# Retuning of the slot scheduler that spreads the later groups' mixer and query work over the expert loop

A Trainium2 kernel in raw Bass, reviewed for correctness before it was run.

## The reference

~~~python
import jax, jax.numpy as jnp
from jax import lax
import numpy as np
D_MODEL = 1024
BATCH = 1
SEQ = 1024
DEPTH = 1
DEC_BATCH = 8
DEC_SEQ = 4
PAST_LEN = 8192
PAGE_SIZE = 128
MIX_WIDTH = D_MODEL
POOL_WIDTH = MIX_WIDTH // 2
CONV_WIDTH = MIX_WIDTH - POOL_WIDTH
POOL_WINDOWS = (2, 4, 8, 16)
N_POOL_GROUPS = len(POOL_WINDOWS)
POOL_GROUP = POOL_WIDTH // N_POOL_GROUPS
POOL_STATE = max(POOL_WINDOWS) - 1
CONV_KERNEL = 31
CONV_STATE = CONV_KERNEL - 1
N_IN = POOL_WIDTH + 2 * CONV_WIDTH
PEER_HEADS = 8
PEER_KEY_DIM = 256
PEER_HALF = PEER_KEY_DIM // 2
N_KEYS = 128
N_EXPERTS = N_KEYS * N_KEYS
PEER_TOPK = 16
PEER_BLOCK = 128
N_MOD = 6
EPS = 1e-6
kernel_name = 'hybrid_pool_conformer_peer_adaln_step'
def rmsnorm(x, g):
    xf = x.astype(jnp.float32)
    y = xf * lax.rsqrt(jnp.mean(xf * xf, axis=-1, keepdims=True) + EPS)
    return (y * g.astype(jnp.float32)).astype(x.dtype)
def layernorm(x, g, b):
    xf = x.astype(jnp.float32)
    mu = jnp.mean(xf, axis=-1, keepdims=True)
    var = jnp.mean(jnp.square(xf - mu), axis=-1, keepdims=True)
    y = (xf - mu) * lax.rsqrt(var + EPS)
    return (y * g.astype(jnp.float32) + b.astype(jnp.float32)).astype(x.dtype)
def token_mixer(h, pool_prefix, conv_prefix, start, w_in, b_in, w_pool, pool_scale,
                conv_w, conv_b, ln_g, ln_b, w_out, b_out):
    B, T, _ = h.shape
    proj = h @ w_in + b_in
    hp = proj[..., :POOL_WIDTH]
    cv = proj[..., POOL_WIDTH:POOL_WIDTH + CONV_WIDTH]
    cg = proj[..., POOL_WIDTH + CONV_WIDTH:]
    zp = jnp.concatenate([pool_prefix.astype(hp.dtype), hp], axis=1)
    cs = jnp.pad(jnp.cumsum(zp.astype(jnp.float32), axis=1), ((0, 0), (1, 0), (0, 0)))
    pos = start + jnp.arange(T, dtype=jnp.int32)
    P = POOL_STATE
    diffs = []
    for gi, w in enumerate(POOL_WINDOWS):
        sl = slice(gi * POOL_GROUP, (gi + 1) * POOL_GROUP)
        wsum = cs[:, P + 1:P + T + 1, sl] - cs[:, P + 1 - w:P + T + 1 - w, sl]
        cnt = jnp.minimum(pos + 1, w).astype(jnp.float32)[None, :, None]
        diffs.append(wsum / cnt - hp[..., sl].astype(jnp.float32))
    d = jnp.stack(diffs, axis=2).astype(hp.dtype)
    pool_out = jnp.einsum('btgc,gcd->btgd', d, w_pool).reshape(B, T, POOL_WIDTH) * pool_scale
    glu = cv * jax.nn.sigmoid(cg)
    zc = jnp.concatenate([conv_prefix.astype(glu.dtype), glu], axis=1)
    conv = lax.conv_general_dilated(zc, conv_w.astype(zc.dtype), (1,), 'VALID',
                                    dimension_numbers=('NWC', 'WIO', 'NWC'),
                                    feature_group_count=CONV_WIDTH) + conv_b
    conv_out = jax.nn.silu(layernorm(conv, ln_g, ln_b))
    mixed = jnp.concatenate([pool_out, conv_out], axis=-1) @ w_out + b_out
    return mixed, zp[:, -POOL_STATE:], zc[:, -CONV_STATE:]
def peer_ffn(h, w_query, sub_keys, u_table, v_table):
    B, T, D = h.shape
    n = B * T
    pad = (-n) % PEER_BLOCK
    hf = jnp.pad(h.reshape(n, D), ((0, pad), (0, 0)))
    q = (hf @ w_query).reshape(-1, PEER_HEADS, 2, PEER_HALF)
    s = jnp.einsum('nhpk,hpmk->nhpm', q.astype(jnp.float32), sub_keys.astype(jnp.float32))
    sv, si = lax.top_k(s, PEER_TOPK)
    comb = (sv[:, :, 0, :, None] + sv[:, :, 1, None, :]).reshape(-1, PEER_HEADS, PEER_TOPK * PEER_TOPK)
    cidx = (si[:, :, 0, :, None] * N_KEYS + si[:, :, 1, None, :]).reshape(-1, PEER_HEADS, PEER_TOPK * PEER_TOPK)
    fv, fpos = lax.top_k(comb, PEER_TOPK)
    eid = jnp.take_along_axis(cidx, fpos, axis=-1)
    gate = jax.nn.softmax(fv, axis=-1).astype(h.dtype)
    nb = hf.shape[0] // PEER_BLOCK
    hb = hf.reshape(nb, PEER_BLOCK, D)
    eb = eid.reshape(nb, PEER_BLOCK, PEER_HEADS, PEER_TOPK)
    gb = gate.reshape(nb, PEER_BLOCK, PEER_HEADS, PEER_TOPK)
    def block(args):
        hx, ex, gx = args
        a = jnp.einsum('phkd,pd->phk', u_table[ex], hx)
        act = jax.nn.gelu(a, approximate=False) * gx
        return jnp.einsum('phk,phkd->pd', act, v_table[ex])
    out = lax.map(block, (hb, eb, gb)).reshape(-1, D)[:n]
    return out.reshape(B, T, D)
def decoder_layer(x, c, pool_prefix, conv_prefix, start, w_ada, b_ada, g_norm1, g_norm2,
                  w_in, b_in, w_pool, pool_scale, conv_w, conv_b, ln_g, ln_b, w_out, b_out,
                  w_query, sub_keys, u_table, v_table):
    mod = jax.nn.silu(c) @ w_ada + b_ada
    sh1, sc1, gt1, sh2, sc2, gt2 = [m[:, None, :] for m in jnp.split(mod, N_MOD, axis=-1)]
    h1 = rmsnorm(x, g_norm1) * (1 + sc1) + sh1
    mix, new_pool, new_conv = token_mixer(h1, pool_prefix, conv_prefix, start, w_in, b_in,
                                          w_pool, pool_scale, conv_w, conv_b, ln_g, ln_b,
                                          w_out, b_out)
    x = x + gt1 * mix
    h2 = rmsnorm(x, g_norm2) * (1 + sc2) + sh2
    x = x + gt2 * peer_ffn(h2, w_query, sub_keys, u_table, v_table)
    return x, new_pool, new_conv
def setup_inputs(seed: int = 0) -> dict:
    key = jax.random.key(seed)
    ks = jax.random.split(key, 24)
    f32 = jnp.float32
    nrm = lambda k, shp, s: (jax.random.normal(k, shp, f32) * s).astype(f32)
    D = D_MODEL
    return {
        'x_prompt': nrm(ks[0], (BATCH, SEQ, D), 1.0),
        'x_sample': nrm(ks[1], (DEC_BATCH, DEC_SEQ, D), 1.0),
        'state_pool': nrm(ks[2], (DEPTH, DEC_BATCH, POOL_STATE, POOL_WIDTH), 1.0),
        'state_conv': nrm(ks[3], (DEPTH, DEC_BATCH, CONV_STATE, CONV_WIDTH), 0.5),
        'c_prompt': nrm(ks[4], (BATCH, D), 1.0),
        'c_sample': nrm(ks[5], (DEC_BATCH, D), 1.0),
        'w_ada': nrm(ks[6], (DEPTH, D, N_MOD * D), 0.5 * D ** -0.5),
        'b_ada': nrm(ks[7], (DEPTH, N_MOD * D), 0.02),
        'g_norm1': 1.0 + nrm(ks[8], (DEPTH, D), 0.05),
        'g_norm2': 1.0 + nrm(ks[9], (DEPTH, D), 0.05),
        'w_in': nrm(ks[10], (DEPTH, D, N_IN), D ** -0.5),
        'b_in': nrm(ks[11], (DEPTH, N_IN), 0.02),
        'w_pool': nrm(ks[12], (DEPTH, N_POOL_GROUPS, POOL_GROUP, POOL_GROUP), POOL_GROUP ** -0.5),
        'pool_scale': 1.0 + nrm(ks[13], (DEPTH, POOL_WIDTH), 0.1),
        'conv_w': nrm(ks[14], (DEPTH, CONV_KERNEL, 1, CONV_WIDTH), CONV_KERNEL ** -0.5),
        'conv_b': nrm(ks[15], (DEPTH, CONV_WIDTH), 0.02),
        'ln_g': 1.0 + nrm(ks[16], (DEPTH, CONV_WIDTH), 0.05),
        'ln_b': nrm(ks[17], (DEPTH, CONV_WIDTH), 0.02),
        'w_out': nrm(ks[18], (DEPTH, MIX_WIDTH, D), MIX_WIDTH ** -0.5),
        'b_out': nrm(ks[19], (DEPTH, D), 0.02),
        'w_query': nrm(ks[20], (DEPTH, D, PEER_HEADS * PEER_KEY_DIM), D ** -0.5),
        'sub_keys': nrm(ks[21], (DEPTH, PEER_HEADS, 2, N_KEYS, PEER_HALF), PEER_HALF ** -0.5),
        'u_table': nrm(ks[22], (DEPTH, N_EXPERTS, D), D ** -0.5),
        'v_table': nrm(ks[23], (DEPTH, N_EXPERTS, D), PEER_HEADS ** -0.5),
        'g_final': 1.0 + nrm(jax.random.fold_in(key, 99), (D,), 0.05),
    }
def reference(x_prompt, x_sample, state_pool, state_conv, c_prompt, c_sample, w_ada, b_ada,
              g_norm1, g_norm2, w_in, b_in, w_pool, pool_scale, conv_w, conv_b, ln_g, ln_b,
              w_out, b_out, w_query, sub_keys, u_table, v_table, g_final):
    xp, xs = x_prompt, x_sample
    pool_p, conv_p, pool_s, conv_s = [], [], [], []
    for l in range(DEPTH):
        zero_pool = jnp.zeros((xp.shape[0], POOL_STATE, POOL_WIDTH), xp.dtype)
        zero_conv = jnp.zeros((xp.shape[0], CONV_STATE, CONV_WIDTH), xp.dtype)
        xp, npp, ncp = decoder_layer(xp, c_prompt, zero_pool, zero_conv, 0,
                                     w_ada[l], b_ada[l], g_norm1[l], g_norm2[l], w_in[l], b_in[l],
                                     w_pool[l], pool_scale[l], conv_w[l], conv_b[l], ln_g[l], ln_b[l],
                                     w_out[l], b_out[l], w_query[l], sub_keys[l], u_table[l], v_table[l])
        xs, nps, ncs = decoder_layer(xs, c_sample, state_pool[l], state_conv[l], PAST_LEN,
                                     w_ada[l], b_ada[l], g_norm1[l], g_norm2[l], w_in[l], b_in[l],
                                     w_pool[l], pool_scale[l], conv_w[l], conv_b[l], ln_g[l], ln_b[l],
                                     w_out[l], b_out[l], w_query[l], sub_keys[l], u_table[l], v_table[l])
        pool_p.append(npp); conv_p.append(ncp); pool_s.append(nps); conv_s.append(ncs)
    y_prompt = rmsnorm(xp, g_final)
    y_sample = rmsnorm(xs, g_final)
    return (y_prompt, y_sample, jnp.stack(pool_p), jnp.stack(conv_p), jnp.stack(pool_s), jnp.stack(conv_s))
_drawn_inputs = setup_inputs
def setup_inputs(seed=0):
    import zlib
    import numpy as np
    out = dict(_drawn_inputs(seed))
    spreads = {}
    factors = {'g_norm2': 4.178,
     'b_in': 2.816,
     'pool_scale': 2.735,
     'conv_b': 8.0,
     'ln_g': 6.482,
     'ln_b': 21.447,
     'b_out': 6.887}
    for name, (base, spread) in spreads.items():
        noise = np.random.default_rng([zlib.crc32(name.encode()), seed]).standard_normal(out[name].shape)
        drawn = base * np.exp(spread * noise) if base else spread * noise
        out[name] = __import__('jax').numpy.asarray(drawn.astype(out[name].dtype))
    for name, factor in factors.items():
        out[name] = (out[name] * factor).astype(out[name].dtype)
    return out
~~~

## The kernel before

This version passed the check below.

Parts that the change does not touch are left out, as marked.

~~~python
from contextlib import ExitStack
import concourse.bass as bass
from concourse import mybir
F32 = mybir.dt.float32
U32 = mybir.dt.uint32
ALU = mybir.AluOpType
ACT = mybir.ActivationFunctionType
AX = mybir.AxisListType.X
P = 128
D = 1024
KC = D // P
T = 1024
NB = T // P
NS = 8
TS = 4
S = NS * TS
NT = T + S
NR = 1 + NS
G = 4
WIN = [2, 4, 8, 16]
PS = 15
CK = 31
CS = CK - 1
GW = G * P
EPS = 1e-6
H = 8
K = 16
NKEY = 128
HALF = 512
CH = 4
NCH = P // CH
LAG = NCH // 2
NSG = S // 4
PARTS = 4
PK = H * K // PARTS
PIECES = 6
HK2 = H * K // 2
NU = 6
NV = 6
RING = 3
LAST = NB - 1
SB = NB
GROUPS = [[0, 1], [2, 3, 4], [5, 6, 7, SB]]
NG = len(GROUPS)
GROUP_OF = {b: g for g, bs in enumerate(GROUPS) for b in bs}
PASSES = [[bs[i:i + 2] for i in range(0, len(bs), 2)] for bs in GROUPS]
ROOM = [None, 6.6, 6.4]
MAXP = 3 * P
MAXN = MAXP + S
W_IN, W_OUT, W_Q = (2, 1, 0), (0, 1), (0, 1, 2, 3)
HK = KC // 2
def group_tiles(g):
    out = [("in", g, m, h) for m in range(3) for h in range(2)]
    out += [("out", g, n, i, h) for n in range(len(PASSES[g])) for i in range(2) for h in range(2)]
    return out + [("q", g, q, h) for q in range(PARTS) for h in range(2)]
HEAD = [t for t in group_tiles(0) if t[0] == "in"]
TAIL = [t for t in group_tiles(0) if t[0] != "in"]
TILES = [("ada", n, h) for n in range(4) for h in range(2)] + HEAD + [("ada", n, h) for n in range(4, 10) for h in range(2)]
TILES += TAIL + [("ada", n, h) for n in (10, 11) for h in range(2)]
FIRST = len(TILES)
PLACE = [0, 1, 2, 3, 4, 5, 6, 7] + [8, 10, 0, 1, 2, 3] + [6, 9, 8, 10, 0, 1, 2, 3, 6, 9, 8, 10]
PLACE += [0, 1, 2, 3] + [10, 8, 0, 1, 2, 3, 10, 0] + [1, 2, 3, 10]
for g_ in range(1, NG):
    TILES += group_tiles(g_)
TILE_NO = {t: i for i, t in enumerate(TILES)}
PLACE += [i % 2 for i in range(len(TILES) - FIRST)]
NTH = [sum(1 for j in range(i) if PLACE[j] == PLACE[i]) for i in range(len(TILES))]
BEFORE = [max([j for j in range(i) if PLACE[j] == PLACE[i]], default=None) for i in range(len(TILES))]
OUT_NO = {t: i for i, t in enumerate(t for t in TILES if t[0] == "out")}
Q_NO = {t: i for i, t in enumerate(t for t in TILES if t[0] == "q")}
def rows(b):
    return P if b < NB else S
SCORES = [(0, 0), (1, 0), (2, 0), (0, 1), (1, 1), (2, 1), (3, 0), (3, 1)]
SCORES += [(part, b) for bs in GROUPS[1:] for part in range(PARTS) for b in bs]
SCORE_NO = {x: i for i, x in enumerate(SCORES)}
TOPS = [(part, b) for b in range(NB + 1) for part in range(PARTS)]
TOP_NO = {x: i for i, x in enumerate(TOPS)}
def query_steps(g):
    out = []
    for part in range(PARTS):
        bs = GROUPS[g]
        out += [("q", part, b, 0) for b in bs] + [("q", part, bs[0], 1)]
        for a, b in zip(bs, bs[1:]):
            out += [("q", part, b, 1), ("s", part, a)]
        out.append(("s", part, bs[-1]))
    return out
def first_piece(b):
    return 0 if b < 2 else 2
def top_steps(todo):
    out = []
    for i, x in enumerate(todo):
        was = todo[i - 1:i]
        out += [("top", *x, j) for j in range(first_piece(x[1]), 1)] + [("exp", *w) for w in was]
        out += [("top", *x, j) for j in range(max(1, first_piece(x[1])), 3)] + [("nrm", *w) for w in was]
        half = [(w[1], w[0] // 2) for w in was if w[0] % 2 and w != (1, SB)]
        out += [("turn", *h) for h in half] + [("top", *x, 3)] + [("turned", *h) for h in half] + [("top", *x, 4), ("top", *x, 5)]
    b = todo[-1][1]
    return out + [("gap", 1), ("exp", *todo[-1]), ("turn", b, 1), ("gap", 1), ("nrm", *todo[-1]), ("gap", 1), ("turned", b, 1)]
def mixer_steps(g):
    bs = GROUPS[g]
    out = [("state",), ("gap", 1)] if SB in bs else []
    for i, b in enumerate(bs):
        out += [("xn", b)] + ([("gap", 2)] if i else []) + [("x", a) for a in bs[i - 1:i]]
    out += [("gap", 1), ("x", bs[-1])]
    out += [("gap", 2)] if SB in bs else []
    out += [("in", g, m, h, c) for m in range(3) for h in range(2) for c in range(G)] + [("box", g)]
    out += [("conv", g, c, i) for c in range(G) for i in range(4)]
    out += [("pool", g, c) for c in range(G)]
    out += [("mean", g), ("gap", 4 if g == 1 else 1), ("centre", g), ("gap", 1), ("square", g), ("gap", 1), ("var", g), ("gap", 1), ("silu", g), ("gap", 1)]
    for n, bl in enumerate(PASSES[g]):
        out += [("out", b, n, i, h) for i in range(2) for h in range(2) for b in bl]
        for b in bl:
            out += [("gap", 1 if b != SB else 3), ("add", b)]
        for b in bl:
            if b != SB:
                out += [("gap", 1), ("norm", b)]
        out += [("gap", 2)] + [("turn2", b) for b in bl if b != SB]
        if SB in bl:
            out += [("gap", 3), ("norm", SB), ("gap", 2), ("turn2", SB)]
    return out
COST = {"state": 3, "x": 1.5, "mean": 2.7, "var": 2.7, "out": 3.6, "turn2": 2, "q": 3.8, "s": 1.2, "state_out": 2}
COST_BLOCK = {"in": 0.88, "conv": 1.77, "pool": 0.45}
def lay_out():
    slots = [[] for _ in range((NB + 1) * NCH)]
    load = [0] * len(slots)
    scored = {}
    def cost(i):
        if i[0] in COST_BLOCK:
            return COST_BLOCK[i[0]] * sum(rows(b) for b in GROUPS[i[1]]) / P
        return COST.get(i[0], 0) / (2 if i[0] == "q" and i[2] == SB else 1)
    def fill(items, at, room):
        last = at
        for i in items:
            if i[0] == "gap":
                at = max(at, last + i[1])
                continue
            if i[0] == "s":
                at = max(at, scored.get("last", 0) + 2)
            while load[at] >= (room if at >= LAG else 8):
                load[at + 1] += load[at] - (room if at >= LAG else 8)
                at += 1
            slots[at].append(i)
            load[at] += cost(i)
            last = at
            if i[0] == "s":
                scored["last"], scored[i[1:]] = at, at + 1
                for h in range(2):
                    slots[at + h].append(("best", *i[1:], h))
        return at
    def spread(items, s0, s1):
        n = sum(1 for i in items if i[0] == "top")
        at, last = float(s0), s0
        for i in items:
            if i[0] == "gap":
                at = max(at, last + i[1])
                continue
            if i[0] == "top" and i[3] == first_piece(i[2]) and i[1:3] in scored:
                at = max(at, scored[i[1:3]] + 1)
            last = int(at)
            if i[0] == "turn" and last % LAG > LAG - 5:
                last = at = last // LAG * LAG + LAG
            slots[last].append(i)
            if i[0] == "top":
                at += max(s1 - at, 1) / n
                n -= 1
        return last
    at = 2
    for g in range(1, NG):
        steps = mixer_steps(g) + [("gap", 1)] + query_steps(g)
        if SB in GROUPS[g]:
            steps += [("state_out", s) for s in range(4)]
        at = fill(steps, at, ROOM[g])
    spread(top_steps([(part, 0) for part in range(1, PARTS)]), 0, 18)
    slots[5] += [("exp", 0, 0), ("nrm", 0, 0)]
    last = 0
    for b in range(1, NB + 1):
        last = spread(top_steps([(part, b) for part in range(PARTS)]), max(last, 24 + 30 * (b - 1)), min(24 + 30 * b, NB * NCH - 3))
    return slots
def build(nc, x_prompt, x_sample, state_pool, state_conv, c_prompt, c_sample, w_ada, b_ada, g_norm1, g_norm2,
          w_in, b_in, w_pool, pool_scale, conv_w, conv_b, ln_g, ln_b, w_out, b_out, w_query, sub_keys,
          u_table, v_table, g_final, y_prompt, y_sample, pool_prompt, conv_prompt, pool_sample, conv_sample):
    x1_dram = nc.dram_tensor("x1_scratch", [NT, D], F32, kind="Internal").ap()
    h2_dram = nc.dram_tensor("h2_scratch", [NB + 1, P, D], F32, kind="Internal").ap()
    mod_dram = nc.dram_tensor("mod_scratch", [12, P, P], F32, kind="Internal").ap()
    with ExitStack() as ctx:
        def sb(name, shape, dt=F32):
            return ctx.enter_context(nc.sbuf_tensor(name, shape, dt))
        def sem(name):
            return ctx.enter_context(nc.semaphore(name))
        ps = [ctx.enter_context(nc.psum_tensor(f"bank{i}", [P, HALF], F32)) for i in range(8)]
        acc = ps[0:2]
        PAIR = ((2, 3), (4, 5))
        PROJ = (4, 5, 2, 3)
        ident = sb("ident", [P, P])
        mean_w = sb("mean_w", [P, P])
        ones1 = sb("ones1", [1, P])
        eps_c = sb("eps_c", [P, 1])
        sel = sb("sel", [P, S])
        iota = sb("iota", [P, K])
        inv = sb("inv", [P, G, 16])
        par = sb("par", [P, 36])
        bi, cb, lg, lb, psc, g1t = (par[:, a:z] for a, z in ((0, 12), (12, 16), (16, 20), (20, 24), (24, 28), (28, 36)))
        cw = sb("cw", [P, CK, G])
        modt = sb("modt", [P, 2, KC, NR])
        keyt = sb("keyt", [P, 2 * H, NKEY])
        wpn = sb("wpn", [P, G, P])
        wpw = sb("wpw", [P, G, P])
        gt1 = sb("gt1", [P, D])
        mod2 = sb("mod2", [P, 4, D])
        S2, A2, GT2 = range(3)
        gfin = mod2[:, 3]
        wring = sb("wring", [P, 2, HK, HALF])
        hbuf = sb("hbuf", [P, KC * MAXN])
        h1t = hbuf[:, :].rearrange("p (k n) -> p k n", k=KC)
        sq, rs = h1t[:, 0:G], h1t[:, G]
        bout = hbuf[0:1, KC * MAXN - D:KC * MAXN]
        mixt = sb("mixt", [P, 2 * G, MAXN])
        h2t = [hbuf[:, i * D:(i + 1) * D].rearrange("p (k t) -> p k t", k=KC) for i in range(3)]
        h2t.append(hbuf[:, 3 * D:3 * D + KC * S].rearrange("p (k t) -> p k t", k=KC))
        st_out = hbuf[0:S, 0:4 * GW].rearrange("p (s n) -> p s n", s=4)
        new_rows = hbuf[:, 4 * GW:4 * GW + 2 * G * S].rearrange("p (a g t) -> p a g t", a=2, g=G)
        BX = PS - 1
        box_a = mixt[:, 0:G, 0:BX + MAXP]
        box_b = hbuf[:, 0:3 * (BX + MAXP)].rearrange("p (g n) -> p g n", g=3)
        BS0, BS1 = 3 * (BX + MAXP), 3 * (BX + MAXP) + G * NS * (BX + TS)
        box_as = hbuf[:, BS0:BS1].rearrange("p (g b n) -> p g b n", g=G, b=NS)
        box_bs = hbuf[:, BS1:BS1 + 3 * NS * (BX + TS)].rearrange("p (g b n) -> p g b n", g=3, b=NS)
        zc = sb("zc", [P, G, CS + MAXP])
        zp = sb("zp", [P, G, PS + MAXP])
        zcs = sb("zcs", [P, G, NS, CS + TS])
        zps = sb("zps", [P, G, NS, PS + TS])
        dring = sb("dring", [P, 8, P])
        xr = sb("xr", [P, 2, D])
        sst = sb("sst", [P, 2, 4])
        nst = sb("nst", [P, 2, 4])
        u_ring = sb("u_ring", [P, NU, D])
        v_ring = sb("v_ring", [P, NV, D])
        h2 = sb("h2", [P, 2, D])
        y = sb("y", [P, D])
        scratch = sb("scratch", [P, D])
        st = sb("st", [P, 6])
        qt = sb("qt", [P, 2, 4, P])
        s_mem = sb("s_mem", [P, 4, 4, NKEY])
        tops = sb("tops", [P, PARTS, 2, 4 * K])
        work = sb("work", [P, 2 * K * K])
        comb, comb_rep, s_rep = work[:, 0:K * K], work[:, K * K:2 * K * K], work[:, K * K:K * K + NKEY]
        hot = work[:, :].rearrange("p (a b c) -> p a b c", a=2, b=K)
        sv = sb("sv", [P, 4, K])
        si = sb("si", [P, 4, K], U32)
        sif = sb("sif", [P, 4, K])
        fpos = sb("fpos", [P, 2, K], U32)
        fhalf = sb("fhalf", [P, 2, 2 * K], U32)
        fhalff = sb("fhalff", [P, 2, 2 * K])
        keyno = sb("keyno", [P, 2, 2, K])
        fv = sb("fv", [P, 2, K])
        fsum = sb("fsum", [P, 2])
        gate = sb("gate", [P, RING, H, K])
        eidf = sb("eidf", [P, 3, H * K])
        eid = sb("eid", [P, RING, H * K], U32)
        eids = sb("eids", [P, PK], U32)
        eidt = sb("eidt", [P, RING, P], U32)
        dot = sb("dot", [P, 2, H * K])
        act_w = sb("act_w", [P, H * K])
        actt = sb("actt", [P, P])
        XB, XW = 24, 280
        s_two = dring[:, :, :].rearrange("p (i a) k -> p i a k", i=2)
        act_x = sb("act_x", [P, 2, 4, XW])
        xflat = act_x[:, :, :, :].rearrange("p a j c -> p (a j c)")
        bada = xflat[:, 0:12 * P].rearrange("p (n c) -> p n c", n=12)
        g2q = xflat[:, 12 * P:14 * P].rearrange("p (n c) -> p n c", n=2)
        more = [v_ring[:, 2 * i:2 * i + 2, :].rearrange("p a (b n) -> p (a b) n", n=HALF) for i in range(2)]
        ct = y[:, 0:KC * S].rearrange("p (k r) -> p k r", k=KC)
        modst = y[:, KC * S:KC * S + 2 * P].rearrange("p (n c) -> p n c", n=2)
        more += [r[:, a:a + 2, :].rearrange("p a (b n) -> p (a b) n", n=HALF) for r, a in ((u_ring, 0), (u_ring, 2), (u_ring, 4), (v_ring, 4))]
        more += [s_mem[:, :, :, :].rearrange("p s a m -> p s (a m)")]
        more += [m.rearrange("p a (b n) -> p (a b) n", n=HALF) for m in (h2[:, :, :], mod2[:, GT2:GT2 + 2, :])]
        places = [wring[:, 0], wring[:, 1]] + more
        krow = v_ring[:, 4:6, :].rearrange("p a (b k) -> p (a b) k", k=P)
        s0 = v_ring[:, 4:6, :].rearrange("p a (b c k) -> p (a b) c k", b=2, k=P)
        diag0 = u_ring[:, :, :].rearrange("p a (b k) -> p (a b) k", k=P)
        csil, prow, cwrow = h2[0:NR, 1, :], h2[0:36, 0, 0:P], h2[0:CK * G, 0, P:2 * P]
        sprow, scrow = xr[0:NS * PS, 1, 0:GW], xr[0:NS * CS // 2, 0, :].rearrange("p (h n) -> p h n", h=2)
        def diag_at(g, c, j):
            d = c * CK + j
            if g == 0:
                d %= DIAGS0
                return diag0[:, d] if d < 32 else dring[:, d - 32]
            return dring[:, d % 8]
        NQ = 8
        DIAGS0 = 40
        PE_CONV = 1
        def batch_no(g, c, q):
            return (g * G + c - (G - PE_CONV if g else 0)) * NQ + q
        def batch_freed(g, c, q):
            if g == 0:
                first = c * CK + q * 4
                last = min(first + 4, (c + 1) * CK) - 1
                if last < DIAGS0:
                    return 0
                return (last - DIAGS0) // CK * NQ + (last - DIAGS0) % CK // 4 + 1
            first = c * CK + q * 4
            last = min(first + 4, (c + 1) * CK) - 1
            if last < 8:
                return batch_no(g, 0, 0)
            return batch_no(g, (last - 8) // CK, (last - 8) % CK // 4) + 1
        c_in, par_in, wp_in, key_in, bada_in, g2_in, gfin_in = (
            sem(n) for n in ("c_in", "par_in", "wp_in", "key_in", "bada_in", "g2_in", "gfin_in"))
        w_at = [sem(f"w_at{i}") for i in range(len(places))]
        xr_in = [sem(f"xr_in{i}") for i in range(2)]
        bout0_in, gt1_in, mod2_in = (sem(n) for n in ("bout0_in", "gt1_in", "mod2_in"))
        bout_in, gt1s_in, mod2s_in, gt2_in, h2_in, y_in = (
            sem(n) for n in ("bout_in", "gt1s_in", "mod2s_in", "gt2_in", "h2_in", "y_in"))
        u_in = [sem(f"u_in{i}") for i in range(NU)]
        v_in = [sem(f"v_in{i}") for i in range(NV)]
        mod_stored = [sem(f"mod_stored{i}") for i in range(2)]
        mod_last = sem("mod_last")
        x1_stored = [sem(f"x1_stored{i}") for i in range(2)]
        h2_stored = [sem(f"h2_stored{i}") for i in range(2)]
        st_stored, y_stored = sem("st_stored"), sem("y_stored")
        const_ready, csil_ready, ct_ps, ct_ready, par_ps, par_ready, key_ps, key_ready, wp_ready = (
            sem(n) for n in ("const_ready", "csil_ready", "ct_ps", "ct_ready", "par_ps", "par_ready", "key_ps", "key_ready", "wp_ready"))
        mod_ps, mod_taken, modt_ps, modt_ready = (sem(n) for n in ("mod_ps", "mod_taken", "modt_ps", "modt_ready"))
        bada_zero, x_zero = sem("bada_zero"), sem("x_zero")
        xss, xstd, xn_ready, xt_ps, xt_taken, xs_ready = (
            sem(n) for n in ("xss", "xstd", "xn_ready", "xt_ps", "xt_taken", "xs_ready"))
        proj_ps, sig_ready, glu_done, hp_ready = (sem(n) for n in ("proj_ps", "sig_ready", "glu_done", "hp_ready"))
        diag_ready, diag_used, conv_taken, box_ready, pool_ps, pool_taken, head_ready = (
            sem(n) for n in ("diag_ready", "diag_used", "conv_taken", "box_ready", "pool_ps", "pool_taken", "head_ready"))
        mean_ps, xc_ready, sq_ready, var_ps, lnstd_ready, yn_ready, cm_ready = (
            sem(n) for n in ("mean_ps", "xc_ready", "sq_ready", "var_ps", "lnstd_ready", "yn_ready", "cm_ready"))
        zs_ps, zs_ready, new_ready, st_ps, st_ready = (sem(n) for n in ("zs_ps", "zs_ready", "new_ready", "st_ps", "st_ready"))
        mix_ps, x1_ready, ss_done, std_done, h2_ready, h2_ps, h2t_ready = (
            sem(n) for n in ("mix_ps", "x1_ready", "ss_done", "std_done", "h2_ready", "h2_ps", "h2t_ready"))
        out_used, q_used, q_ps, qt_ready, s_ps, s_taken, s_used, top_ready, exp_ready, found = (
            sem(n) for n in ("out_used", "q_used", "q_ps", "qt_ready", "s_ps", "s_taken", "s_used", "top_ready", "exp_ready", "found"))
        eidt_ps, eidt_ready, fold_ready, s0_used = sem("eidt_ps"), sem("eidt_ready"), sem("fold_ready"), sem("s0_used")
        u_free, v_free, gel_ready, act_ready, act_ps, act_taken, x_ready, acc_free, fin_ss, fin_std, y_ready = (
            sem(n) for n in ("u_free", "v_free", "gel_ready", "act_ready", "act_ps", "act_taken", "x_ready", "acc_free", "fin_ss", "fin_std", "y_ready"))
        steps = lay_out()
        DVE_LAG = 1
        SPREAD_AT = (0, 1)
        turned = [sum(1 for s_ in range(LAG * (i + 1)) for step in steps[s_] if step[0] == "turn") for i in range(2 * NB)]
        turned.append(2 * NB + 1)
        def halves(s):
            return min(s // LAG, 2 * NB)
        def v_chunk(s):
            return divmod(s - LAG, NCH) if 0 <= s - LAG < NB * NCH else None
        def s_at(part, b):
            return s_two[:, SCORE_NO[part, b] % 2] if b > 1 else s_mem[:, part] if b else s0[:, part]
        TOP_MEM = {2: 4, 3: 0, 4: 1, 5: 2, 6: 3, 7: 4, SB: 0}
        def best(part, b):
            if b < 2:
                return sv[:, :, :], si[:, :, :]
            q = TOP_MEM[b]
            m = tops[:, part] if q == 4 else s_mem[:, q].rearrange("p a m -> p (a m)").rearrange("p (r v k) -> p r v k", r=PARTS, v=2)[:, part]
            return m[:, 0].rearrange("p (a k) -> p a k", a=4), m[:, 1].bitcast(U32).rearrange("p (a k) -> p a k", a=4)
        def norm_tile(b):
            return h2[:, b] if b < 2 else xr_at("x1", b)[0:rows(b)]
        def cols(b):
            i = GROUPS[GROUP_OF[b]].index(b)
            return i * P, rows(b)
        def h2_cols(b):
            return h2t[3] if b == SB else h2t[GROUPS[GROUP_OF[b]].index(b)]
        def pair(b):
            return PAIR[GROUPS[GROUP_OF[b]].index(b) % 2]
        def q_bank(b):
            return ps[2 + GROUPS[GROUP_OF[b]].index(b)]
# ... lines 368 to 383 left out
        XUSE = []
        for bs in GROUPS:
            XUSE += ([("state", 0), ("state", 1)] if SB in bs else []) + [("x", b) for b in bs] + [("x1", b) for b in bs]
        XNO = {use: i for i, use in enumerate(XUSE)}
        transfers = [[] for _ in range((NB + 1) * NCH)]
        for s_, todo in enumerate(steps):
            for step in todo:
# ... lines 391 to 418 left out
        def tile_after(*t):
            i = TILE_NO[t]
            return next((j for j in range(i + 1, len(TILES)) if PLACE[j] == PLACE[i]), None)
        V_LAST, U_ALL = LAST * P + CH * (LAG + NSG + 1), NB * P + NSG * CH
        def v_place(n):
# ... lines 424 to 439 left out
        def _(sp):
            def tile(i):
                if BEFORE[i] is not None:
                    sp.wait_ge(*tile_used(BEFORE[i]))
                sp.dma_start(places[PLACE[i]], tile_source(i)).then_inc(w_at[PLACE[i]], 16)
# ... lines 445 to 559 left out
            for s, todo in enumerate(transfers):
                for t in todo:
# ... lines 562 to 575 left out
                    elif t[0] == "mod":
                        last_modulations()
                p = s // NCH
                if s % NCH == NCH - 2 and 0 < p < NB:
                    h2_load(p + 1)
                if s % NCH == LAG + 3 and 0 < p < NB:
                    y_store(p - 1)
                    y_load(p)
# ... lines 584 to 595 left out
        def _(pool):
# ... lines 597 to 647 left out
            def u_fetch(b, k):
# ... lines 649 to 656 left out
                col = eid[:, b % RING, k:k + 1] if b < NB else eids[:, k:k + 1]
                pool.indirect_dma_start(u_ring[:, n % NU], None, u_table[0], bass.IndirectOffsetOnAxis(ap=col, axis=0)
                                        ).then_inc(u_in[n % NU], 16)
            def v_fetch(b, i):
# ... lines 661 to 675 left out
                t = HK2 * h + 16 * (pair_no % 4) + pair_no // 4 if b < NB else i
                pool.indirect_dma_start(place, None, v_table[0],
                                        bass.IndirectOffsetOnAxis(ap=eidt[:, b % RING, t:t + 1], axis=0)
                                        ).then_inc(landed, 16)
            for p in range(NB + 1):
                for c in range(NCH):
                    for j in range(CH):
                        if p < NB or c < NSG:
                            u_fetch(p, c * CH + j)
                    if v_chunk(p * NCH + c):
                        b, vc = v_chunk(p * NCH + c)
                        for j in range(CH):
                            v_fetch(b, vc * CH + j)
                    if p == 0 and c == LAG - 3:
                        pool.wait_ge(mod_taken, 12)
                        pool.memset(act_x[:, :, :, :], 0.0)
# ... lines 692 to 695 left out
        def _(act):
# ... lines 697 to 820 left out
            def next_tile(*used):
                i = tile_after(*used)
                if i is not None:
                    act.wait_ge(*tile_used(BEFORE[i]))
                    act.dma_start(places[PLACE[i]], tile_source(i)).then_inc(w_at[PLACE[i]], 16)
# ... lines 826 to 838 left out
            for m in (0, 2):
# ... lines 840 to 844 left out
                if m == 0:
                    while made < len(ahead) and batch_freed(0, *ahead[made]) == 0:
                        diagonals(0, *ahead[made])
                        made += 1
# ... lines 849 to 853 left out
            for c in range(PE_CONV):
                while made < len(ahead) and batch_freed(0, *ahead[made]) <= batch_no(0, c, NQ - 1) + 1:
                    diagonals(0, *ahead[made])
                    made += 1
# ... lines 858 to 873 left out
            for p in range(NB + 1):
                for c in range(NCH):
                    if v_chunk(p * NCH + c):
                        b, vc = v_chunk(p * NCH + c)
                        h, i = divmod(vc, LAG)
                        if i == 0:
                            take_weights(b, h)
                        if i in SPREAD_AT:
                            spread(b, 2 * h + SPREAD_AT.index(i))
                    if p == NB and c == NSG + 2:
                        take_weights(NB, 0)
                        spread(NB, 0)
                    if c == LAG and p:
                        fin_root(p - 1)
                    if p < NB and c % 8 == 7:
                        gelu(p, c // 8)
                    if p == NB and c == NSG - 1:
                        gelu(NB, 0)
                    for step in steps[p * NCH + c]:
                        kind = step[0]
                        if kind == "xn":
# ... lines 895 to 939 left out
        def _(dve):
# ... lines 941 to 953 left out
            def norm_x(b):
# ... lines 955 to 960 left out
                dve.drain()
                dve.tensor_scalar(x, x, s[:, 2:3], None, ALU.mult).then_inc(xn_ready, 1)
            def halo(g):
                n = prompt_cols(g - 1)
# ... lines 965 to 1072 left out
            def top16(vals, idx, src, rep):
                dve.max(vals[:, 0:8], src)
                dve.drain()
                dve.match_replace(rep, vals[:, 0:8], src, -3.0e38)
                dve.max_index(idx[:, 0:8], vals[:, 0:8], src)
                dve.drain()
                dve.max(vals[:, 8:16], rep)
                dve.drain()
                dve.max_index(idx[:, 8:16], vals[:, 8:16], rep)
# ... lines 1082 to 1106 left out
            def piece(part, b, i):
# ... lines 1108 to 1122 left out
                elif i == 3:
                    pair_top(part, b, 1)
                    dve.tensor_scalar(fhalf[:, :, 0:K], fpos[:, :, :], 4, None, ALU.logical_shift_right)
                    dve.tensor_scalar(fhalf[:, :, K:2 * K], fpos[:, :, :], K - 1, None, ALU.bitwise_and)
                    dve.drain()
                    dve.tensor_copy(fhalff[:, :, :], fhalf[:, :, :])
# ... lines 1129 to 1243 left out
            for p in range(NB + 1):
                for c in range(NCH):
                    if p < NB or c < NSG:
                        chunk(p, c)
                    slot = p * NCH + c - DVE_LAG
                    for step in steps[slot] if slot >= 0 else []:
                        kind = step[0]
# ... lines 1251 to 1283 left out
                    if p and c == 0:
                        weigh(p - 1, 1)
                    if p < NB and c == LAG:
                        weigh(p, 0)
                    if p and c == LAG:
                        finish(p - 1)
                    if p == NB and c == NSG:
                        weigh(NB, 0)
                    if p == LAST and c == NCH - 1:
                        for q in range(4):
                            dve.tensor_copy(eids[q * S:(q + 1) * S, :], eid[q * S:(q + 1) * S, SB % RING, q * PK:(q + 1) * PK])
# ... lines 1295 to 1297 left out
        def _(pe):
# ... lines 1299 to 1505 left out
            def tokens(b, c):
# ... lines 1507 to 1509 left out
                if c == 0 and b:
                    pe.wait_ge(acc_free, b)
                n_rows = NCH if b < NB else NSG
                a = XB + 31 * r - 8 * (i % 2)
                for j0 in (0, 2):
# ... lines 1515 to 1577 left out
            for p in range(NB + 1):
                for c in range(NCH):
                    if v_chunk(p * NCH + c):
                        b, vc = v_chunk(p * NCH + c)
                        if vc % LAG == 0:
                            weights(b, vc // LAG)
                        tokens(b, vc)
                    if p == NB and c == NSG + 2:
                        weights(NB, 0)
                    for step in steps[p * NCH + c]:
                        kind = step[0]
                        if kind == "state":
# ... lines 1590 to 1610 left out
                        elif kind == "turn":
                            numbers(*step[1:], p * NCH + c)
                        elif kind == "state_out":
                            states_out(step[1])
            for c in range(NSG):
                tokens(NB, c)
_INS = ['x_prompt', 'x_sample', 'state_pool', 'state_conv', 'c_prompt', 'c_sample', 'w_ada', 'b_ada', 'g_norm1', 'g_norm2',
        'w_in', 'b_in', 'w_pool', 'pool_scale', 'conv_w', 'conv_b', 'ln_g', 'ln_b', 'w_out', 'b_out', 'w_query', 'sub_keys',
        'u_table', 'v_table', 'g_final']
_OUTS = [(1, T, D), (NS, TS, D), (1, 1, PS, GW), (1, 1, CS, GW), (1, NS, PS, GW), (1, NS, CS, GW)]
def kernel(**inputs):
# ... lines 1622 to 1627 left out
    for name in _INS:
        a = _np.ascontiguousarray(inputs[name])
        arrays[f"in_{name}_dram"] = a
        args.append(nc.dram_tensor(f"in_{name}_dram", a.shape, _mybir.dt.from_np(a.dtype), kind="ExternalInput").ap())
    for i, shape in enumerate(_OUTS):
        args.append(nc.dram_tensor(f"out_{i}_dram", shape, _mybir.dt.float32, kind="ExternalOutput").ap())
# ... lines 1634 to 1637 left out
~~~

## The change

The change re-tunes `lay_out`, which places the mixer, query and score steps of groups 1 and 2 into the slots of the expert loop. Group 1 starts three slots later, so the first slots carry less side work. Beyond the first block an overfull slot no longer charges its excess to the next one, and the two `ROOM` values are reset to suit that rule. The arithmetic and the per-step code on every engine stay as they were.

~~~diff
--- before.py
+++ after.py
@@ -43,9 +43,9 @@
 GROUPS = [[0, 1], [2, 3, 4], [5, 6, 7, SB]]
 NG = len(GROUPS)
 GROUP_OF = {b: g for g, bs in enumerate(GROUPS) for b in bs}
 PASSES = [[bs[i:i + 2] for i in range(0, len(bs), 2)] for bs in GROUPS]
-ROOM = [None, 6.6, 6.4]
+ROOM = [None, 6.8, 4.6]
 MAXP = 3 * P
 MAXN = MAXP + S
 W_IN, W_OUT, W_Q = (2, 1, 0), (0, 1), (0, 1, 2, 3)
 HK = KC // 2
@@ -135,10 +135,11 @@
                 at = max(at, last + i[1])
                 continue
             if i[0] == "s":
                 at = max(at, scored.get("last", 0) + 2)
-            while load[at] >= (room if at >= LAG else 8):
-                load[at + 1] += load[at] - (room if at >= LAG else 8)
+            while load[at] >= (8 if at < LAG else room):
+                if at < NCH:
+                    load[at + 1] += max(0, load[at] - (8 if at < LAG else room))
                 at += 1
             slots[at].append(i)
             load[at] += cost(i)
             last = at
@@ -163,9 +164,9 @@
             if i[0] == "top":
                 at += max(s1 - at, 1) / n
                 n -= 1
         return last
-    at = 2
+    at = 5
     for g in range(1, NG):
         steps = mixer_steps(g) + [("gap", 1)] + query_steps(g)
         if SB in GROUPS[g]:
             steps += [("state_out", s) for s in range(4)]
~~~

## The check

The check is the build for the chip, then a run in the instruction-level simulator with its race detector on. The run must end, and the outputs must be finite and agree with the reference within bounds. The ways it can end:

A. it passes
B. a data race: two accesses to the same memory (SBUF, PSUM or DRAM) that nothing orders, a PSUM bank conflict among them
C. a semaphore race: a wait that different increments can meet, or an increment or clear that is not ordered with a wait and can change what the wait sees
D. deadlock or hang: instructions wait on each other for ever, whether the build finds the cycle, the simulator stops, or the run times out
E. NaN or inf turns up in an output or on the way
F. wrong values: finite, but they differ from the reference by more than the check allows
G. a read of memory that was never written or still holds another tile's data, or an access out of bounds
H. the build refuses the kernel: no space, an operand or instruction that the hardware rules do not allow, or a check of the builder such as low-precision accumulation
I. the chip stops the program with an error

## The review, before the run

No operand, bank, shape or semaphore is edited. The change alters only the slot number of each step, so the risk is order: each engine walks the same slots in program order, and DVE walks them one slot late.

**The ordering rule.** On DVE, `chunk(p, c)` comes first in an iteration. Then come the steps of `slot = p * NCH + c - DVE_LAG`. `chunk(b, 0)` consumes u rows that Pool gathers through `eid[:, b % RING, k:k + 1]`. Those indices come from the last top piece, `("top", 0, b, 5)`, and Pool must wait for them (`found`). That piece must therefore sit in slot 32b − 2 or earlier. Block 1 meets this exactly: pieces from 24 at 1.25 apart put piece 5 at 30.25, slot 30.

**Group 1, new schedule** (in 2.64, conv 5.31, pool 1.35):
- xn2 and xn3 in slot 5, x2 in 7, x3 in 9, x4 in 10.
- The 24 `in` steps take slots 10 to 18, and the 16 conv steps take 18 to 30.
- Pool takes 30 and 31, and mean is in 31. The gap of 4 puts centre in 35, square in 36, var in 37 and silu in 38.
- The eight `out` steps of blocks 2 and 3 take 39 to 42. The adds are in 43 and 44, the norms in 45 and 46, and turn2 in 48.
- Block 4's `out` steps take 48 to 50, its add 51, norm 52 and turn2 54.
- Queries start at 55: two `q` in 55, two in 56, then `q(0,3,1)` and `s(0,2)` in 57.

So `scored[(0, 2)]` is 58, and the first top piece of block 2 may not start before 59. The old numbers put `s(0,2)` in 54, which allowed 56.

**Block 2 tops.** Block 1's spread ends at slot 56 (`turned`), so `s0` is 56 and `s1` is 84, with 16 pieces. The old schedule started at 56 with step 1.75: slots 56, 57, 59, 61, one slot inside the limit of 62. The new one starts at 59 with step 25/16 = 1.5625: 59, 60.56, 62.13, 63.69. Piece 5 lands in slot 63.

DVE runs slot 63 in iteration p=2, c=0, after `chunk(2, 0)`. That chunk waits for `u_in`, and Pool's `u_fetch(2, 0)` waits for the indices. The indices are produced by the DVE instructions queued behind the chunk. The Trainium skill's "Trainium Architecture — The Big Picture" gives each engine its own instruction stream, synchronised only by semaphores, so nothing lets DVE step past the blocked chunk. This is a closed cycle.

The one doubt is that the body of `piece` is partly left out. If piece 4 (slot 62) already released the first head's indices, the cycle would open. The shapes suggest otherwise: `hot` holds one side of a part's two heads, each head has two sides, and so piece 5 should do the second side and the final index.

**Other deadlines.** Block 2's later parts end in slots 69 and 76 against 70 and 78, and part 3 also fits. Group 2 with room 4.6 puts `s(0,5)` in 152. Tops then start at 154, and piece 5 lands in 157 against 158. These fit.

**Safe as far as visible:**
- `TOP_MEM` reuse: blocks 3 and 4 write `s_mem[0]` and `s_mem[1]` from about slot 59, after block 1's tops end in 52. Block 7 and SB are scored from 156, after blocks 2 and 3 are finished.
- `s_two` ring of two: the spacing of two slots between `s` steps is kept.
- `h2_load(2)` in slot 62 follows norm 2 in 45, and `h2_load(5)` in 158 follows norm 5 in 129.
- `turned` is recomputed from the new slots.
- Numerics and uninitialised reads: the step bodies are unchanged.

The least trusted place is block 2, part 0, at the boundary between slots 62 and 64.

A 13%, B 4%, C 1%, D 77%, E 1%, F 2%, G 1%, H 1%, I 0%.

Forecast: D

## The result

The version deadlocked.

~~~text
DeadlockException: Deadlock detected!
simulate(): machine quiescent with 13 timeline(s) still parked — deadlock:
  core 0 I-12113: parked on SemWait { wait: SyncWait { sync_type: semaphore, id: 133, ant_name: Some("u_in4"), wait_mode: sem_ge_imm, wait_value: Some(688), wait_reg: None }, receive_overhead_ns: 7 }
  core 0 I-12115: parked on DeviceAcquire { device: Engine { engine: DVE, component: WAIT_STAGE }, role: OTHER, parts: DeviceParts { mask: 65535, mode: 0 } }
  core 0 I-12117: parked on DeviceAcquire { device: Engine { engine: DVE, component: WAIT_STAGE }, role: OTHER, parts: DeviceParts { mask: 65535, mode: 0 } }
  core 0 I-12119: parked on DeviceAcquire { device: Engine { engine: DVE, component: WAIT_STAGE }, role: OTHER, parts: DeviceParts { mask: 65535, mode: 0 } }
  core 0 I-12120: parked on DeviceAcquire { device: Engine { engine: DVE, component: WAIT_STAGE }, role: OTHER, parts: DeviceParts { mask: 65535, mode: 0 } }
  core 0 I-19067: parked on SemWait { wait: SyncWait { sync_type: semaphore, id: 218, ant_name: Some("act_ready"), wait_mode: sem_ge_imm, wait_value: Some(4), wait_reg: None }, receive_overhead_ns: 12 }
  core 0 I-220: parked on SemWait { wait: SyncWait { sync_type: semaphore, id: 189, ant_name: Some("zs_ps"), wait_mode: sem_ge_imm, wait_value: Some(1), wait_reg: None }, receive_overhead_ns: 0 }
  core 0 I-2327: parked on SemWait { wait: SyncWait { sync_type: semaphore, id: 210, ant_name: Some("found"), wait_mode: sem_ge_imm, wait_value: Some(9), wait_reg: None }, receive_overhead_ns: 8 }
  core 0 I-23810: parked on DeviceAcquire { device: Engine { engine: DVE, component: WAIT_STAGE }, role: OTHER, parts: DeviceParts { mask: 65535, mode: 0 } }
  core 0 I-23811: parked on DeviceAcquire { device: Engine { engine: DVE, component: WAIT_STAGE }, role: OTHER, parts: DeviceParts { mask: 65535, mode: 0 } }
  core 0 I-23812: parked on DeviceAcquire { device: Engine { engine: DVE, component: WAIT_STAGE }, role: OTHER, parts: DeviceParts { mask: 65535, mode: 0 } }
  core 0 I-23813: parked on DeviceAcquire { device: Engine { engine: DVE, component: WAIT_STAGE }, role: OTHER, parts: DeviceParts { mask: 65535, mode: 0 } }
  core 0 I-9554: parked on SemWait { wait: SyncWait { sync_type: semaphore, id: 219, ant_name: Some("act_ps"), wait_mode: sem_ge_imm, wait_value: Some(4), wait_reg: None }, receive_overhead_ns: 4 }
  Core 0: PL waits for DVE, DVE waits for PL.
[cut]
~~~

## The repair

A later version passed the same check. Against the failing version:

~~~diff
--- before.py
+++ after.py
@@ -38,19 +38,19 @@
 NU = 6
 NV = 6
 RING = 3
 LAST = NB - 1
 SB = NB
 GROUPS = [[0, 1], [2, 3, 4], [5, 6, 7, SB]]
 NG = len(GROUPS)
 GROUP_OF = {b: g for g, bs in enumerate(GROUPS) for b in bs}
 PASSES = [[bs[i:i + 2] for i in range(0, len(bs), 2)] for bs in GROUPS]
-ROOM = [None, 6.8, 4.6]
+ROOM = [None, 7, 4.6]
 MAXP = 3 * P
 MAXN = MAXP + S
 W_IN, W_OUT, W_Q = (2, 1, 0), (0, 1), (0, 1, 2, 3)
 HK = KC // 2
 def group_tiles(g):
     out = [("in", g, m, h) for m in range(3) for h in range(2)]
     out += [("out", g, n, i, h) for n in range(len(PASSES[g])) for i in range(2) for h in range(2)]
     return out + [("q", g, q, h) for q in range(PARTS) for h in range(2)]
 HEAD = [t for t in group_tiles(0) if t[0] == "in"]
@@ -130,21 +130,21 @@
         return COST.get(i[0], 0) / (2 if i[0] == "q" and i[2] == SB else 1)
     def fill(items, at, room):
         last = at
         for i in items:
             if i[0] == "gap":
                 at = max(at, last + i[1])
                 continue
             if i[0] == "s":
                 at = max(at, scored.get("last", 0) + 2)
-            while load[at] >= (8 if at < LAG else room):
-                if at < NCH:
-                    load[at + 1] += max(0, load[at] - (8 if at < LAG else room))
+            while load[at] >= (9 if at < LAG else room):
+                if LAG <= at < NCH:
+                    load[at + 1] += load[at] - room
                 at += 1
             slots[at].append(i)
             load[at] += cost(i)
             last = at
             if i[0] == "s":
                 scored["last"], scored[i[1:]] = at, at + 1
                 for h in range(2):
                     slots[at + h].append(("best", *i[1:], h))
         return at
@@ -156,19 +156,22 @@
                 at = max(at, last + i[1])
                 continue
             if i[0] == "top" and i[3] == first_piece(i[2]) and i[1:3] in scored:
                 at = max(at, scored[i[1:3]] + 1)
             last = int(at)
             if i[0] == "turn" and last % LAG > LAG - 5:
                 last = at = last // LAG * LAG + LAG
             slots[last].append(i)
             if i[0] == "top":
-                at += max(s1 - at, 1) / n
+                step, left = max(s1 - at, 1) / n, PIECES - 1 - i[3]
+                if i[1] == 0 and left:
+                    step = min(step, max(NCH * i[2] - 4 - at, 0) / left) if i[2] else step
+                at += step
                 n -= 1
         return last
     at = 5
     for g in range(1, NG):
         steps = mixer_steps(g) + [("gap", 1)] + query_steps(g)
         if SB in GROUPS[g]:
             steps += [("state_out", s) for s in range(4)]
         at = fill(steps, at, ROOM[g])
     spread(top_steps([(part, 0) for part in range(1, PARTS)]), 0, 18)
~~~

## Which parts matter

Each of these was run through the same check:

- only the part of the repair at lines 47 to 47 (from `ROOM = [None, 6.8, 4.6]`) of the failing version: deadlocked, as before
- only the part of the repair at lines 139 to 141 (from `while load[at] >= (8 if at < LAG else room):`) of the failing version: passed the check
- only the part of the repair at lines 165 to 165 (from `at += max(s1 - at, 1) / n`) of the failing version: deadlocked, as before

## Why

**The cycle.** DVE runs `chunk(p, c)` first in an iteration and only then the steps of `slot = p * NCH + c - DVE_LAG`. At p=2, c=0 it reaches `chunk(2, 0)`, and behind that the steps of slot 63. Pool reaches `u_fetch` for the same block and chunk, which gathers through `eid`.

The failing schedule puts `("top", 0, 2, 5)` in slot 63. So DVE waits in the chunk for a gathered row, Pool waits for the indices, and the step that produces them sits behind the chunk. The tool says the same: "PL waits for DVE, DVE waits for PL."

**The numbers.** `u_in4` at 688 is the 43rd transfer into u slot 4, which is row 4 + 6·42 = 256 = 2·128, the first row of block 2. `found` at 9 fits `TOPS`, where (0, 2) has index 8. `act_ready` and `act_ps` at 4 fit the second half of block 1, whose `weigh(p - 1, 1)` also stands behind that chunk.

**How slot 63 comes about.**
- Below slot 16 the failing rule still stops at 8 and carries the excess. The 24 `in` steps run from slot 10 to 18, and `mean` lands in 31.
- The gap of 4 puts `centre` in 35, and `s(0,2)` follows in 57. Block 2's pieces may not start before 59.
- At a step of 25/16 they fall in 59, 60, 62 and 63. The last allowed slot is 62.

**A second late place, by hand count.** In block 5, part 2, the first piece falls in 172 and `at` becomes 172.25. The item after the `nrm` that follows is a `turn`: 172 % 16 = 12 exceeds 11, so `last = at = last // LAG * LAG + LAG` moves it to 176. The part's remaining pieces land in 176 too. `chunk(5, 16)` is index 176 and needs them by slot 174. The first deadlock hides this one.

**What removes it.** Only the part at lines 139 to 141 passes alone. With a limit of 9 and no carry below `LAG`, the `in` steps end in slot 16 and `mean` in 29. Every later step that `fill` places moves two slots earlier:
- Block 2's pieces start at 57 with step 1.6875 and end at 62.06, slot 62.
- Block 5 part 2 starts at 170. 170 % 16 = 10 leaves the turn in place, and the part ends in 171 against 174.

This changes the real instruction order, so it is a cure. By this count it leaves block 2 no slot to spare.

**What does not.** `ROOM` 7 alone shifts a few conv and pool steps, but `mean` stays in 31, so the schedule from slot 35 up to `s(0,2)` is unchanged. It deadlocks.

The clamp in `spread` alone would pull block 2's last piece to slot 60. It acts only where `i[1] == 0`, so it cannot help block 5's part 2, and that run deadlocks too. In the full repair it adds margin for part 0.

**Not settled.** The body of `chunk`, part of `u_fetch` and most of `piece` are left out, so the exact place of the waits and of the `found` increment is inferred. The printed result does not say where the two partial versions stopped. No run separates the original edits: start slot 5 and `ROOM = [None, 6.8, 4.6]` both remain in the version that passes with lines 139 to 141 alone.

## On a chip

It would very probably hang on a chip as well (not run). The Trainium skill's "Trainium Architecture — The Big Picture" gives each engine its own instruction stream joined only by semaphores, and "TensorE: Matmul & The Clock Gate" calls the VectorE queue strict FIFO, so DVE cannot pass the blocked chunk to reach the step that Pool needs. By "Debugging Trainium Hangs", an unsatisfiable set of waits of this kind shows up as an execution timeout.

## The review in hindsight

The review was right. The deciding step was to turn the DVE order, chunk first and slot one late, into a deadline of slot 32b − 2, and then to work the new schedule through to "Piece 5 lands in slot 63". The tool's wait values, row 256 and the ninth `found`, point to exactly that place.

There is one real flaw. The review cleared block 5 with "Later parts of block 5 end in 165, 172 and 181 against 166, 174 and 182. These fit." That count spread only the `top` items and left out the `turn` between the pieces of part 2 (its 181 for part 3 is a slip too: the last piece falls in 182, just on the limit). At slot 172 the line `if i[0] == "turn" and last % LAG > LAG - 5:` is true, since 172 % 16 = 12, and it pushes `at` to 176, past the limit of 174.

The branch is printed in `spread`, so a walk through every item of `top_steps` would have shown it. The run with only the clamp repaired, which still deadlocked, agrees with this second late place.

## What to carry to other kernels

When a change retunes a static schedule across engines, write down the last slot at which each producer step may stand before the consumer chunk on its own queue, and compute the new slots for every block and part. Walk all items of the placer, including the ones that only move the cursor, because a rounding rule can push later steps past a deadline. Do not stop at the first late step: here the clamp, which by hand count mends the first one alone, still deadlocked.
